# A change to a kernel

A Trainium2 kernel in Tile. Each change is traced through the code before it is run; then its result is given, and at the end why.

## The inputs

From the reference program:

~~~python
D_MODEL = 1024
BATCH = 1
SEQ = 1024
DEPTH = 1
GLA_HEADS = 4
GLA_DK = 64
GLA_DV = 128
GLA_RANK = 16
GLA_TAU = 16.0
GLA_CHUNK = 64
SGU_GROUPS = 4
SGU_DC = 128
SGU_CHUNK = 128
D_FF = 4 * D_MODEL
EPS = 1e-6
GLA_QK = GLA_HEADS * GLA_DK
GLA_V = GLA_HEADS * GLA_DV
SGU_W = SGU_GROUPS * SGU_DC
D_MIX = GLA_V + SGU_W
IN_SIZES = (GLA_QK, GLA_QK, GLA_V, GLA_V, GLA_RANK, GLA_RANK, SGU_W, SGU_W)
D_IN = GLA_QK * 2 + GLA_V * 2 + GLA_RANK * 2 + SGU_W * 2
SPLIT_POINTS = (GLA_QK, 2 * GLA_QK, 2 * GLA_QK + GLA_V, 2 * GLA_QK + 2 * GLA_V,
                2 * GLA_QK + 2 * GLA_V + GLA_RANK, 2 * GLA_QK + 2 * GLA_V + 2 * GLA_RANK,
                2 * GLA_QK + 2 * GLA_V + 2 * GLA_RANK + SGU_W)
_first_inputs = first_inputs
_narrow_inputs = first_inputs
D_MIX_2 = 2 * D_MODEL
D_SSM = D_MIX_2 // 2
SSM_HEAD_DIM = 64
SSM_HEADS = D_SSM // SSM_HEAD_DIM
SSM_GROUPS = 2
SSM_HEADS_PER_GROUP = SSM_HEADS // SSM_GROUPS
D_STATE = 128
D_CONV = 5
CHUNK = 128
def setup_inputs(seed=0):
    out = dict(first_inputs(seed))
    for name, value in second_inputs(seed + 1).items():
        if name != "x":
            out[name + "_2"] = value
    for name, value in third_inputs(seed + 2).items():
        if name != "x":
            out[name + "_3"] = value
    return out
def setup_inputs(seed=0):
    import zlib
    import numpy as np
    out = dict(_drawn_inputs(seed))
    spreads = {}
    factors = {}
    for name, (base, spread) in spreads.items():
        noise = np.random.default_rng([zlib.crc32(name.encode()), seed]).standard_normal(out[name].shape)
        drawn = base * np.exp(spread * noise) if base else spread * noise
        out[name] = __import__('jax').numpy.asarray(drawn.astype(out[name].dtype))
    for name, factor in factors.items():
        out[name] = (out[name] * factor).astype(out[name].dtype)
    return out
~~~

## The kernel

This version passes the check below. Parts that the changes do not touch are left out, as marked.

~~~python
import math
from contextlib import ExitStack
import numpy as np
import concourse.bass as bass
import concourse.tile as tile
from concourse import mybir
from concourse._compat import with_exitstack
from concourse.masks import make_identity
F32 = mybir.dt.float32
F32R = mybir.dt.float32r
BF16 = mybir.dt.bfloat16
U8 = mybir.dt.uint8
I32 = mybir.dt.int32
AF = mybir.ActivationFunctionType
OP = mybir.AluOpType
AX = mybir.AxisListType
PSUM = bass.MemoryType.PSUM
DRAM = bass.MemoryType.DRAM
S = 1024
NT = 8
ROW_BUFS = 34
LOW = 2000
A = 3
MAN = ('PE', 'DVE', 'Activation', 'Pool')
PCOLS = {}
_n = 0
for _name, _w in (
    ("nm", 8), ("ba", 4), ("glag", 4), ("sgug", 4), ("nmlp", 8),
    ("leg", 8), ("leb", 8), ("cw2", 60), ("cb2", 12), ("subln", 1), ("ssg", 8),
    ("ln3", 8), ("cw3", 248), ("cb3", 8), ("cng", 8), ("cnb", 8), ("bpw", 8), ("lb", 16),
    ("on", 8), ("peg", 8),
):
    PCOLS[_name] = (_n, _w)
    _n += _w
NPCOL = _n
class Kern:
    def __init__(self, ctx, tc, a):
# ... lines 38 to 41 left out
        self.cst = e(tc.tile_pool(name="cst", bufs=1))
        self.big = e(tc.tile_pool(name="big", bufs=2))
        self.rows = e(tc.tile_pool(name="rows", bufs=ROW_BUFS))
        self.sm = e(tc.tile_pool(name="sm", bufs=2))
        self.ps = e(tc.tile_pool(name="ps", bufs=2, space=PSUM))
        self.dr = e(tc.tile_pool(name="dr", bufs=1, space=DRAM))
        c = self.cst
        self.pv = c.tile([128, NPCOL], F32, name="pv")
        self.ident = c.tile([128, 128], F32, name="ident")
        make_identity(nc, self.ident)
    def consts(self):
        self.nc.sync.dma_start(self.pv, self.a["params"])
    def row(self, dt=F32, name="r", shape=(128, 1024)):
        return self.rows.tile(list(shape), dt, name=name, tag="row")
    def mm(self, shape=(128, 1024)):
        return self.ps.tile(list(shape), F32, name="mm", tag="mm")
    def tp(self, shape=(128, 4, 128)):
        return self.ps.tile(list(shape), F32, name="tp", tag="tp")
    def ax(self, shape=(128, 4, 128)):
        return self.ps.tile(list(shape), F32, name="ax", tag="ax")
    def small(self, shape, name, dt=F32, bufs=2):
        return self.sm.tile(list(shape), dt, name=name, tag=name, bufs=bufs)
    def p(self, name, i=0, n=1):
        o, w = PCOLS[name]
        return self.pv[:, o + i:o + i + n]
    def dram(self, name, shape, dt=F32):
        return self.dr.tile(list(shape), dt, name=name, tag=name)
    def bcast_row(self, name, n, off=0, dst=None):
        src = self.a[name]
        if dst is None:
            dst = self.row(name="bc_" + name)[:, :n]
        self.nc.sync.dma_start(dst, bass.AP(tensor=src.tensor, offset=src.offset + off, ap=[[0, 128], [1, n]]))
        return dst
    def weights(self, src, shape):
        nc = self.nc
        low = nc.gpsimd if self.pool_low else nc.vector
        raw = self.big.tile([128, 2048], F32, name="wraw", tag="wraw")
        nc.sync.dma_start(raw, src)
        hi = self.big.tile([128, 2048], F32R, name="whi", tag="whi")
        lo = self.big.tile([128, 2048], F32R, name="wlo", tag="wlo")
        for s in (slice(0, 1024), slice(1024, 2048)):
            nc.scalar.copy(hi[:, s], raw[:, s])
            low.tensor_sub(lo[:, s], raw[:, s], hi[:, s].bitcast(F32))
        v = lambda t: t.rearrange("p (k c) -> p k c", k=shape[0])
        return v(hi), v(lo)
    def mm3(self, out, lhs, rhs, first=True, last=True):
        t = self.nc.tensor
        t.matmul(out, lhs[0], rhs[0], start=first, stop=False)
        t.matmul(out, lhs[0], rhs[1], start=False, stop=False)
        t.matmul(out, lhs[1], rhs[0], start=False, stop=last)
    def proj_t(self, w, j, hT, m=128):
        out = self.mm((m, 1024))
        nk = len(hT)
        for h in range(2):
            for k in range(nk):
                s = slice(h * 512, h * 512 + 512)
                c = slice(j * m, j * m + m)
                self.mm3(out[:, s], (w[0][:, k, c], w[1][:, k, c]), (hT[k][0][:, s], hT[k][1][:, s]),
                         k == 0, k == nk - 1)
        return out
    def proj_t2(self, w, hT, mid=None):
        out = [self.mm(), self.mm()]
        for h in range(2):
            if h and mid:
                mid()
            s = slice(h * 512, h * 512 + 512)
            for j in range(2):
                c = slice(j * 128, j * 128 + 128)
                for k in range(8):
                    self.mm3(out[j][:, s], (w[0][:, k, c], w[1][:, k, c]), (hT[k][0][:, s], hT[k][1][:, s]), k == 0, k == 7)
        return out
    def proj_n(self, w, hT, toks, n, out=None):
        if out is None:
            out = self.mm((128, len(toks), n))
        nk = len(hT)
        for i, t in enumerate(toks):
            s = slice(t * 128, t * 128 + 128)
            for k in range(nk):
                self.mm3(out[:, i], (hT[k][0][:, s], hT[k][1][:, s]), (w[0][:, k], w[1][:, k]),
                         k == 0, k == nk - 1)
        return out
    def split(self, src, name="h", pool=False):
        hi, lo = self.row(F32R, name + "h"), self.row(F32R, name + "l")
        self.nc.scalar.copy(hi, src)
        (self.nc.gpsimd if pool else self.nc.vector).tensor_sub(lo, src, hi.bitcast(F32))
        return hi, lo
    def rsqrt(self, ssq, shape, scale, eps, name="rs"):
        nc = self.nc
        if len(shape) > 2:
            r = self.row(name=name, shape=[128, 3] + shape[1:])
            v, y, t = r[:, 0], r[:, 1], r[:, 2]
        else:
            v, y, t = (self.small(shape, name + x) for x in "vyt")
        k, d = 0.703952253, 1.0 + 3.1e-7
        nc.vector.tensor_scalar(v, ssq, scale, eps, op0=OP.mult, op1=OP.add)
        nc.vector.tensor_scalar(y.bitcast(I32), v.bitcast(I32), 1, None, op0=OP.logical_shift_right)
        nc.vector.tensor_scalar(y.bitcast(I32), y.bitcast(I32), -1, 0x5F1FFFF9, op0=OP.mult, op1=OP.add)
        for c, e in ((-1.0, 2.38924456), (-0.5 * k ** 3 * d, 1.5 * k * d)):
            nc.vector.tensor_mul(t, y, y)
            nc.vector.scalar_tensor_tensor(t, t, c, v, op0=OP.mult, op1=OP.mult)
            nc.vector.scalar_tensor_tensor(y, t, e, y, op0=OP.add, op1=OP.mult)
        return y
    def rms_rows(self, X, t0, eps, out=None, n=2):
        rs = self.rms_stats(X, t0, eps, n)
        for i in range(n):
            self.nc.vector.tensor_scalar((out or X)[t0 + i], X[t0 + i], rs[:, i:i + 1], None, op0=OP.mult)
    def rms_stats(self, X, t0, eps, n=2):
        ssq = self.small([128, n], f"ssq{n}r", bufs=4)
        for i in range(n):
            self.nc.scalar.activation(self.sm.tile([128, 1024], BF16, name="junk", tag="cb"), X[t0 + i], AF.Square, accum_out=ssq[:, i:i + 1])
        return self.rsqrt(ssq, [128, n], 1.0 / 1024, eps, f"rs{n}r")
    def ln_stats(self, X, t0, eps, sums):
        m = self.small([128, 2], "lnm", bufs=4)
        self.nc.vector.tensor_scalar(m, sums, -1.0 / 1024, None, op0=OP.mult)
        ssq = self.small([128, 2], "ssq2r", bufs=4)
        for i in range(2):
            self.nc.scalar.activation(self.sm.tile([128, 1024], BF16, name="junk", tag="cb"), X[t0 + i], AF.Square, bias=m[:, i:i + 1], accum_out=ssq[:, i:i + 1])
        return m, self.rsqrt(ssq, [128, 2], 1.0 / 1024, eps, "rs2r")
    def new_hT(self):
        return [(self.row(F32R, "hTh"), self.row(F32R, "hTl")) for _ in range(8)]
# ... lines 162 to 180 left out
    def load_rows(self, src, ts=range(8)):
        X = []
        for t in ts:
            r = self.row(name="X")
            self.nc.sync.dma_start(r, src[t * 128:t * 128 + 128])
            X.append(r)
        return X
    def out_add(self, X, mixT, wname, g0, banks=False):
# ... lines 189 to 194 left out
                        self.proj_n(w, mixT, (t,), 512, p)
                        x = X[t][:, c * 512:c * 512 + 512]
                        self.nc.vector.tensor_add(x, p[:, 0], x)
                    continue
                p = self.proj_n(w, mixT, (t0, t0 + 1), 512)
                for i in range(2):
                    x = X[t0 + i][:, c * 512:c * 512 + 512]
                    self.nc.vector.tensor_add(x, p[:, i], x)
    def out_last(self, X, mixT, wname, done, pre, sums=None):
        w = [self.weights(self.a[wname + "_l"][i], (2, 1024)) for i in range(2)]
        for ts, ks in ((range(4), range(4)), (range(4, 8), range(2)), (range(4, 8), range(2, 4))):
            for t in ts:
                p = self.mm()
                for c in range(2):
                    s = slice(c * 512, c * 512 + 512)
                    for k in ks:
                        m = mixT[k]
                        tc = slice(t * 128, t * 128 + 128)
                        self.mm3(p[:, s], (m[0][:, tc], m[1][:, tc]), (w[k // 2][0][:, k % 2, s], w[k // 2][1][:, k % 2, s]),
                                 k == ks[0], k == ks[-1])
                if ks[-1] == 3 and sums is not None:
                    self.nc.vector.scalar_tensor_tensor(X[t], p, 0.0, X[t], op0=OP.add, op1=OP.add, accum_out=sums[:, t:t + 1])
                else:
                    self.nc.vector.tensor_add(X[t], p, X[t])
                if ks[-1] == 3:
                    with self.tc.high_priority():
                        done(t)
            if ks[-1] == 1:
                self.first = pre()
    def mix_load(self, d, k0):
        out = []
        for k in range(4):
            r = self.row(name="mixr")
            self.nc.sync.dma_start(r, d[k0 + k])
            out.append(r)
        return out
    def mix_rows(self, d, k0):
        return [self.split(r, "mx") for r in self.mix_load(d, k0)]
    def gate2(self, p, out):
        t = self.row(name="gt")
        self.nc.scalar.activation(t, p, AF.Tanh, scale=0.5)
        self.nc.vector.scalar_tensor_tensor(out, t, 1.0, p, op0=OP.add, op1=OP.mult)
def block(f):
    def g(K, X):
        with K.tc.tile_pool(name=f.__name__, bufs=1) as K.blk:
            return f(K, X)
    return g
@block
def block1(K, X):
    nc, a = K.nc, K.a
    hT = K.new_hT()
    mixd = K.dram("mixd1", [8, 128, 1024])
    gated = K.dram("gated1", [4, 128, 1024])
    kd, qd = K.dram("kd1", [4, 64, 1024]), K.dram("qd1", [4, 64, 1024])
    vd = K.dram("vd1", [4, 128, 8, 128])
    X, wv = [], []
    for g in range(2):
        X += K.load_rows(a["x"], range(4 * g, 4 * g + 4))
        if not g:
            K.consts()
        wv.append(K.weights(a["w_in1"][8 + g], (8, 256)))
    for q in range(2):
        for t0 in (4 * q, 4 * q + 2):
            K.rms_rows(X, t0, 1e-6)
        K.turn(hT, q, X, "nm")
        for g in range(2):
            p = K.proj_n(wv[g], hT, range(q * 4, q * 4 + 4), 256)
            r = K.row(name="v", shape=(128, 4, 2, 128))
            nc.scalar.copy(r.rearrange("p a b c -> p (a b c)"), p.rearrange("p a b -> p (a b)"))
            for j in range(2):
                nc.sync.dma_start(vd[2 * g + j][:, q * 4:q * 4 + 4], r[:, :, j])
    waf = K.blk.tile([128, 8, 32], F32, name="waf")
    nc.sync.dma_start(waf, a["w_a1"])
    wah, wal = (K.blk.tile([128, 8, 32], F32R, name=n) for n in ("wah", "wal"))
    nc.scalar.copy(wah, waf)
    nc.vector.tensor_sub(wal, waf, wah.bitcast(F32))
    p = K.proj_t((wah, wal), 0, hT, 32)
    aT = K.blk.tile([32, 1024], F32, name="aT")
    nc.scalar.copy(aT, p)
    w2 = K.blk.tile([32, 4, 128], F32, name="w2a")
    nc.gpsimd.memset(w2, 0.0)
    nc.sync.dma_start(w2[0:16, :, 0:64], a["w_a2f"])
    nc.sync.dma_start(w2[16:32, :, 64:128], a["w_a2b"])
    scm = K.blk.tile([128, 1024], BF16, name="scm")
    nc.gpsimd.memset(scm, 1.0)
    scm3 = scm.rearrange("p (n c) -> p n c", c=64)
    nc.gpsimd.memset(scm3[0:64, :, 0:1], 0.0)
    nc.gpsimd.memset(scm3[64:128, :, 63:64], 0.0)
    jp = K.row(name="jp", shape=(128, 128))
    nc.gpsimd.iota(jp, pattern=[[1, 128]], base=0, channel_multiplier=-1, allow_small_or_imprecise_dtypes=True)
    mk = K.blk.tile([128, 2, 128], U8, name="mk1")
    nc.vector.tensor_scalar(mk[:, 0], jp, 0.0, None, op0=OP.is_ge)
    nc.vector.tensor_scalar(mk[:, 1], jp, 0.0, None, op0=OP.is_lt)
    nc.vector.memset(mk[0:64, 0, 64:128], 0)
    nc.vector.memset(mk[64:128, 1, 0:64], 0)
    hg = K.small([128, 4], "hglag", bufs=1)
    nc.vector.tensor_scalar(hg, K.p("glag", 0, 4), 0.5, None, op0=OP.mult)
    for dst, gi, sc in ((kd, 6, 1.0), (qd, 7, 0.125)):
        w = K.weights(a["w_in1"][gi], (8, 256))
        for j in range(2):
            p = K.proj_t(w, j, hT)
            r = K.row(name="kq")
            nc.scalar.activation(r, p, AF.Copy, scale=sc)
            nc.sync.dma_start(dst[2 * j:2 * j + 2].rearrange("h d t -> (h d) t"), r)
    v3 = lambda t: t.rearrange("p (n c) -> p n c", c=64)
    def decays(h):
        e, m = K.row(name="le"), K.row(name="lm")
        for s in range(2):
            sl = slice(s * 512, s * 512 + 512)
            p = K.ax((128, 512))
            nc.tensor.matmul(p, w2[:, h], aT[:, sl], start=True, stop=True)
            nc.scalar.activation(e[:, sl], p, AF.Abs, bias=K.p("ba", h))
            nc.vector.tensor_scalar(m[:, sl], p, K.p("ba", h), 0.0, op0=OP.add, op1=OP.min)
        nc.scalar.activation(e, e, AF.Exp, scale=-1.0)
        nc.scalar.activation(e, e, AF.Ln, bias=1.0)
        nc.vector.tensor_sub(m, m, e)
        c = K.row(name="cum")
        nc.vector.tensor_tensor_scan(c[0:64], scm[0:64], m[0:64], 0.0, op0=OP.mult, op1=OP.add)
        nc.vector.tensor_tensor_scan(c[64:128, ::-1], scm[64:128, ::-1], m[64:128, ::-1], 0.0, op0=OP.mult, op1=OP.add)
        return c
    def gla_load(h):
        kk, qq, V = K.row(name="kk"), K.row(name="qq"), K.row(name="V", shape=(128, 8, 128))
        for u in range(2):
            nc.sync.dma_start(kk[64 * u:64 * u + 64], kd[h])
            nc.sync.dma_start(qq[64 * u:64 * u + 64], qd[h])
        nc.sync.dma_start(V, vd[h])
        return kk, qq, V
    def gla_prep(c, kk, qq):
        c3 = v3(c)
        cm, cl, dec = (K.small([128, 16], n) for n in ("cm", "cl", "dec"))
        nc.vector.tensor_copy(cm[0:64], c3[0:64, :, 32])
        nc.vector.tensor_copy(cm[64:128], c3[64:128, :, 31])
        nc.vector.tensor_copy(cl[0:64], c3[0:64, :, 63])
        nc.vector.tensor_copy(cl[64:128], c3[64:128, :, 0])
        nc.scalar.activation(dec, cl, AF.Exp, scale=1.0 / 16)
        qi, ki, kl = (K.row(name=n) for n in ("qi", "ki", "kl"))
        nc.vector.tensor_tensor(v3(kl), c3, cl[:, :, None].to_broadcast([128, 16, 64]), op=OP.subtract)
        nc.scalar.activation(kl, kl, AF.Exp, scale=-1.0 / 16)
        nc.vector.tensor_mul(kl, kl, kk)
        nc.vector.tensor_tensor(v3(qi), c3, cm[:, :, None].to_broadcast([128, 16, 64]), op=OP.subtract)
        nc.scalar.activation(ki, qi, AF.Exp, scale=-1.0 / 16)
        nc.vector.tensor_mul(ki, ki, kk)
        nc.scalar.activation(qi, qi, AF.Exp, scale=1.0 / 16)
        nc.vector.tensor_mul(qi, qi, qq)
        nc.scalar.activation(c, c, AF.Exp, scale=1.0 / 16)
        nc.gpsimd.tensor_mul(c, c, qq)
        return dec, qi, ki, kl
    def gla(h, qb, V, dec, qi, ki, kl):
        kn = K.row(name="kn", shape=(128, 8, 128))
        for half in range(2):
            p = K.tp()
            for i in range(4):
                t = half * 4 + i
                nc.tensor.transpose(p[:, i], kl[:, t * 128:t * 128 + 128], K.ident)
            nc.scalar.copy(kn[:, half * 4:half * 4 + 4], p)
        kv = [K.row(name="kv", shape=(128, 8, 128)) for _ in range(2)]
        for q in range(2):
            for u in range(2):
                p = K.ax()
                pr = slice(64 * u, 64 * u + 64)
                for i in range(4):
                    t = q * 4 + i
                    nc.tensor.matmul(p[:, i], kn[pr, t], V[pr, t], start=True, stop=True)
                nc.scalar.copy(kv[q][:, u::2], p)
        AT = K.row(name="AT", shape=(128, 8, 128))
        nc.gpsimd.memset(AT, 0.0)
        for half in range(2):
            for dr in range(2):
                p = K.ax()
                for i in range(4):
                    s = slice((half * 4 + i) * 128, (half * 4 + i) * 128 + 128)
                    pr = slice(64 * dr, 64 * dr + 64)
                    nc.tensor.matmul(p[:, i], ki[pr, s], qi[pr, s], start=True, stop=True)
                nc.vector.copy_predicated(AT[:, half * 4:half * 4 + 4], mk[:, dr:dr + 1].to_broadcast([128, 4, 128]), p)
        Si = [K.row(name="Si", shape=(128, 8, 128)) for _ in range(2)]
        at = lambda L, n: L[n // 8][:, n % 8]
        nc.gpsimd.memset(at(Si, 0)[0:64], 0.0)
        nc.gpsimd.memset(at(Si, 15)[64:128], 0.0)
        for n in range(15):
            f, b = slice(0, 64), slice(64, 128)
            m = 15 - n
            nc.vector.scalar_tensor_tensor(at(Si, n + 1)[f], at(Si, n)[f], dec[f, n:n + 1], at(kv, n)[f], op0=OP.mult, op1=OP.add)
            nc.vector.scalar_tensor_tensor(at(Si, m - 1)[b], at(Si, m)[b], dec[b, m:m + 1], at(kv, m)[b], op0=OP.mult, op1=OP.add)
        on = K.row(name="on", shape=(128, 8, 128))
        for half in range(2):
            p = K.ax()
            for i in range(4):
                t = half * 4 + i
                nc.tensor.matmul(p[:, i], AT[:, t], V[:, t], start=True, stop=False, skip_group_check=True)
                for u in range(2):
                    n = 2 * t + u
                    nc.tensor.matmul(p[64 * u:64 * u + 64, i], qb[:, n * 64:n * 64 + 64], at(Si, n), start=False, stop=True, skip_group_check=True)
            nc.scalar.copy(on[:, half * 4:half * 4 + 4], p)
        sq = K.row(name="osq", shape=(128, 8, 128))
        nc.gpsimd.tensor_mul(sq, on, on)
        ssq = K.small([128, 8], "ssq8")
        nc.vector.tensor_reduce(ssq, sq, axis=AX.X, op=OP.add)
        rs = K.rsqrt(ssq, [128, 8], 1.0 / 128, 1e-6, "rs8")
        nc.vector.tensor_tensor(on, on, rs[:, :, None].to_broadcast([128, 8, 128]), op=OP.mult)
        return on
    def gla_out(h, on):
        gt = K.row(name="gl")
        nc.sync.dma_start(gt, gated[h])
        for half in range(2):
            p = K.tp()
            for i in range(4):
                nc.tensor.transpose(p[:, i], on[:, half * 4 + i], K.ident)
            s = slice(half * 512, half * 512 + 512)
            nc.vector.scalar_tensor_tensor(gt[:, s], p.rearrange("p a b -> p (a b)"), hg[:, h:h + 1], gt[:, s], op0=OP.mult, op1=OP.mult)
        return gt
    def gates(g):
        w = K.weights(a["w_in1"][4 + g], (8, 256))
        for j in range(2):
            p = K.proj_t(w, j, hT)
            r = K.row(name="g1")
            K.gate2(p, r)
            nc.sync.dma_start(gated[2 * g + j], r)
    wsT = K.blk.tile([128, 4, 128], F32, name="wsT")
    nc.sync.dma_start(wsT, a["wsT"])
    bsB = K.blk.tile([128, 4, 128], F32, name="bsB")
    K.bcast_row("bs", 512, dst=bsB.rearrange("p a b -> p (a b)"))
    sv = [K.row(name="sv", shape=(128, 2, 512)) for _ in range(4)]
    def sgu_v(g):
        w = K.weights(a["w_in1"][g], (8, 256))
        for q in range(2):
            p = K.proj_n(w, hT, range(q * 4, q * 4 + 4), 256)
            for i in range(2):
                nc.scalar.activation(sv[q * 2 + i][:, :, g * 256:g * 256 + 256], p[:, 2 * i:2 * i + 2], AF.Gelu)
    def sgu_norm():
        for r in range(4):
            f = sv[r].rearrange("p a (g c) -> p (a g) c", g=4)
            sq = K.row(name="svsq", shape=(128, 8, 128))
            nc.gpsimd.tensor_mul(sq, f, f)
            ssq = K.small([128, 8], "ssq8")
            nc.vector.tensor_reduce(ssq, sq, axis=AX.X, op=OP.add)
            rs = K.rsqrt(ssq, [128, 8], 1.0 / 128, 1e-6, "rs8")
            nc.vector.tensor_tensor(f, f, rs[:, :, None].to_broadcast([128, 8, 128]), op=OP.mult)
    def sgu(n):
        w = K.weights(a["w_in1"][2 + n], (8, 256))
        for j in range(2):
            g = 2 * n + j
            p = K.proj_t(w, j, hT)
            su = K.row(name="su")
            nc.scalar.activation(su, p, AF.Gelu)
            mx = K.row(name="sgu")
            for h in range(2):
                p = K.ax()
                for i in range(4):
                    t = h * 4 + i
                    nc.tensor.matmul(p[:, i], sv[t // 2][:, t % 2, g * 128:g * 128 + 128], wsT[:, g], start=True, stop=True)
                o = mx[:, h * 512:h * 512 + 512]
                nc.vector.scalar_tensor_tensor(o.rearrange("p (a b) -> p a b", a=4), p, K.p("sgug", g),
                                               bsB[:, g:g + 1].to_broadcast([128, 4, 128]), op0=OP.mult, op1=OP.add)
            nc.gpsimd.tensor_mul(mx, mx, su)
            nc.sync.dma_start(mixd[4 + g], mx)
    C, L, o, mix = [None] * 4, [None] * 4, [None] * 4, []
    def start(h):
        C[h] = decays(h)
        L[h] = gla_load(h)
    def run(h):
        P = gla_prep(C[h], *L[h][:2])
        o[h] = gla(h, C[h], L[h][2], *P)
        C[h] = L[h] = None
    def end(h):
        mix.append(gla_out(h, o[h]))
        o[h] = None
    start(0)
    gates(0)
    run(0)
    start(1)
    sgu_v(0)
    end(0)
    run(1)
    start(2)
    sgu_v(1)
    sgu_norm()
    end(1)
    run(2)
    gates(1)
    start(3)
    end(2)
    sgu(0)
    run(3)
    sgu(1)
    X = K.load_rows(a["x"])
    end(3)
    K.out_add(X, [K.split(m, "mx") for m in mix], "w_out1", 0)
    mix = K.mix_rows(mixd, 4)
    xn = {}
    def done(t):
        if t == 5:
            K.turn(hT, 0, [xn[i] for i in range(4)], "nmlp")
        if t % 2:
            for i in (t - 1, t):
                xn[i] = K.row(name="xn")
            K.rms_rows(X, t - 1, 1e-6, xn)
    def mlp1(u):
        return K.weights(a["w_mlp1"][u], (8, 256))
    del hT
    hT = K.new_hT()
    K.out_last(X, mix, "w_out1", done, lambda: mlp1(0))
    K.dbg("x_mix", X)
    del mix
    for g in range(8):
        h1 = []
        for u in range(2):
            w = mlp1(2 * g + u) if g + u else K.first
            first = K.proj_t2(w, hT, lambda: K.turn(hT, 1, [xn.pop(i, None) for i in range(8)], "nmlp")) if g + u == 0 else None
            for j in range(2):
                p = first[j] if first else K.proj_t(w, j, hT)
                r, s = K.row(name="mr"), K.row(name="ms")
                hi, lo = K.row(F32R, "m1h"), K.row(F32R, "m1l")
                nc.scalar.activation(r, p, AF.Relu)
                nc.vector.scalar_tensor_tensor(s, p, 0.0, r, op0=OP.max, op1=OP.mult)
                nc.scalar.activation(hi, r, AF.Square)
                nc.vector.tensor_sub(lo, s, hi.bitcast(F32))
                h1.append((hi, lo))
        if g < 7:
            K.out_add(X, h1, "w_mlp2", g, banks=True)
    del hT
    return X, h1
ALPHA = 2.0 ** 0.25
LAM_INIT = 0.8 - 0.6 * math.exp(0.0)
def token_sums(K, sq, ones):
    p = K.ax((128, 8, 1))
    for t in range(8):
        K.nc.tensor.matmul(p[:, t], sq[:, t * 128:t * 128 + 128], ones[:, 0:1], start=True, stop=True)
    return p[:, :, 0]
def spread(K, f, hf):
    p = K.ax()
    for j in range(4):
        K.nc.tensor.matmul(p[:, j], f[:, hf * 4 + j:hf * 4 + j + 1].to_broadcast([128, 128]), K.ident, start=True, stop=True)
    return p.rearrange("p a b -> p (a b)")
@block
def block2(K, X):
    nc, a = K.nc, K.a
    X, h1 = X
    hd = K.dram("hd", [8, 128, 1024])
    gB = K.bcast_row("final_norm_g", 1024)
    gA, bA = K.bcast_row("ln_emb_g", 1024), K.bcast_row("ln_emb_b", 1024)
    nc.gpsimd.tensor_scalar(gA, gA, ALPHA, None, op0=OP.mult)
    nc.gpsimd.tensor_scalar(bA, bA, ALPHA, None, op0=OP.mult)
    sums = K.blk.tile([128, 8], F32, name="sums")
    hT = K.new_hT()
    def done(t):
        if t == 5:
            K.turn(hT, 0, X, "leg", "leb")
        if t % 2:
            rs = K.rms_stats(X, t - 1, 1e-6)
            for i in range(2):
                x = X[t - 1 + i]
                nc.vector.scalar_tensor_tensor(x, x, rs[:, i:i + 1], gB, op0=OP.mult, op1=OP.mult, accum_out=sums[:, t - 1 + i:t + i])
            m, rs = K.ln_stats(X, t - 1, 1e-5, sums[:, t - 1:t + 1])
            for i in range(2):
                x = X[t - 1 + i]
                nc.vector.tensor_scalar(x, x, m[:, i:i + 1], rs[:, i:i + 1], op0=OP.add, op1=OP.mult)
    K.out_last(X, h1, "w_mlp2", done, lambda: K.weights(a["w_xbc"][4], (8, 256)))
    del h1
    def second():
        K.turn(hT, 1, X, "leg", "leb")
        for t in range(8):
            nc.gpsimd.tensor_mul(X[t], X[t], gA)
            nc.gpsimd.tensor_add(X[t], X[t], bA)
            nc.sync.dma_start(hd[t], X[t])
    xd = K.dram("xd", [8, 128, 1024])
    cwh = K.blk.tile([128, 72], F32, name="cwh")
    nc.vector.tensor_scalar(cwh[:, 0:60], K.p("cw2", 0, 60), 0.5, None, op0=OP.mult)
    nc.vector.tensor_scalar(cwh[:, 60:72], K.p("cb2", 0, 12), 0.5, None, op0=OP.mult)
    BT, CT, xT = [], [], []
    BN = [K.row(name="BN", shape=(128, 4, 2, 128)) for _ in range(2)]
    for g in (4, 5, 0, 1, 2, 3):
        w = K.weights(a["w_xbc"][g], (8, 256)) if g != 4 else K.first
        first = K.proj_t2(w, hT, second) if g == 4 else None
        for j in range(2):
            blk = 2 * g + j
            p = first[j] if first else K.proj_t(w, j, hT)
            wc = lambda i: cwh[:, blk * 5 + i:blk * 5 + i + 1]
            r = K.row(name="cv")
            nc.scalar.activation(r, p, AF.Identity, scale=wc(2), bias=cwh[:, 60 + blk:61 + blk])
            for i, o in ((0, -2), (1, -1), (3, 1), (4, 2)):
                dst = slice(max(0, -o), 1024 - max(0, o))
                src = slice(max(0, o), 1024 - max(0, -o))
                nc.vector.scalar_tensor_tensor(r[:, dst], p[:, src], wc(i), r[:, dst], op0=OP.mult, op1=OP.add)
            t = K.row(name="cvt")
            nc.scalar.activation(t, r, AF.Tanh)
            nc.vector.scalar_tensor_tensor(r, t, 1.0, r, op0=OP.add, op1=OP.mult)
            (BT if blk in (8, 9) else CT if blk > 9 else xT).append(r)
        if g == 4:
            for c2 in range(4):
                p = K.tp((128, 2, 2, 128))
                for u in range(2):
                    c = 2 * c2 + u
                    for gg in range(2):
                        nc.tensor.transpose(p[:, u, gg], BT[gg][:, c * 128:c * 128 + 128], K.ident)
                nc.scalar.copy(BN[c2 // 2][:, (c2 % 2) * 2:(c2 % 2) * 2 + 2], p)
        if g in (1, 3):
            for c2 in range(4):
                xr = K.row(name="xnat", shape=(128, 2, 512))
                for u in range(2):
                    c = 2 * c2 + u
                    p = K.tp()
                    for b in range(4):
                        nc.tensor.transpose(p[:, b], xT[b][:, c * 128:c * 128 + 128], K.ident)
                    nc.scalar.copy(xr[:, u], p.rearrange("p a b -> p (a b)"))
                    nc.sync.dma_start(xd[c][:, (g // 2) * 512:(g // 2) * 512 + 512], xr[:, u])
            xT = []
    bn = lambda c, g: BN[c // 4][:, c % 4, g]
    sb = lambda n: K.blk.tile([128, 8, 32], F32, name=n)
    dt, acs, dec, wst, eac = sb("dt"), sb("acs"), sb("dec"), sb("wst"), sb("eac")
    waf = K.blk.tile([128, 8, 32], F32, name="waf")
    nc.sync.dma_start(waf, a["w_dt"])
    wah, wal = (K.blk.tile([128, 8, 32], F32R, name=n) for n in ("wah", "wal"))
    nc.scalar.copy(wah, waf)
    nc.vector.tensor_sub(wal, waf, wah.bitcast(F32))
    p = K.proj_t((wah, wal), 0, hT, 32)
    dtT = K.row(name="dtT")
    nc.scalar.copy(dtT[0:32], p)
    p = K.ax((128, 8, 32))
    for t in range(8):
        nc.tensor.transpose(p[:, t], dtT[0:32, t * 128:t * 128 + 128], K.ident[0:32, 0:32])
    pb = K.blk.tile([128, 32 + 32 + 16], F32, name="pb")
    K.bcast_row("dt_bias", 32, dst=pb[:, 0:32])
    K.bcast_row("A_log", 32, dst=pb[:, 32:64])
    K.bcast_row("D_skip", 16, dst=pb[:, 64:80])
    f2 = lambda n: K.row(name=n, shape=(128, 8, 32))
    u, q2, s2 = f2("dtu"), f2("dtq"), f2("dts")
    nc.vector.tensor_tensor(dt, p, pb[:, None, 0:32].to_broadcast([128, 8, 32]), op=OP.add)
    nc.scalar.activation(u, dt, AF.Abs)
    nc.scalar.activation(u, u, AF.Exp, scale=-1.0)
    nc.vector.tensor_scalar(q2, u, 2.0, None, op0=OP.add)
    nc.vector.reciprocal(q2, q2)
    nc.vector.tensor_mul(u, u, q2)
    nc.vector.tensor_mul(q2, u, u)
    nc.vector.tensor_scalar(s2, q2, 1.0 / 19, None, op0=OP.mult)
    for n in range(8, 0, -1):
        nc.vector.scalar_tensor_tensor(s2, s2, 1.0 / (2 * n + 1), q2, op0=OP.add, op1=OP.mult)
    nc.vector.scalar_tensor_tensor(s2, s2, 1.0, u, op0=OP.add, op1=OP.mult)
    nc.vector.tensor_scalar(dt, dt, 0.0, None, op0=OP.max)
    nc.vector.scalar_tensor_tensor(dt, s2, 2.0, dt, op0=OP.mult, op1=OP.add)
    nc.scalar.activation(pb[:, 32:64], pb[:, 32:64], AF.Exp)
    nc.vector.tensor_scalar(pb[:, 32:64], pb[:, 32:64], -1.0, None, op0=OP.mult)
    dta = f2("dta")
    nc.vector.tensor_tensor(dta, dt, pb[:, None, 32:64].to_broadcast([128, 8, 32]), op=OP.mult)
    jp = K.row(name="jp", shape=(128, 128))
    nc.gpsimd.iota(jp, pattern=[[1, 128]], base=0, channel_multiplier=-1, allow_small_or_imprecise_dtypes=True)
    tri = K.blk.tile([128, 2, 128], F32, name="tri")
    nc.vector.tensor_scalar(tri[:, 0], jp, 0.0, None, op0=OP.is_ge)
    nc.vector.tensor_scalar(tri[:, 1], jp, 0.0, None, op0=OP.is_le)
    ones = K.blk.tile([128, 128], F32, name="ones")
    nc.gpsimd.memset(ones, 1.0)
    p = K.ax((128, 8, 32))
    for d in range(2):
        nc.tensor.matmul(p[:, :, d * 16:d * 16 + 16], tri[:, d], dta[:, :, d * 16:d * 16 + 16], start=True, stop=True)
    nc.vector.tensor_copy(acs, p)
    p = K.ax((128, 8, 32))
    nc.tensor.matmul(p, ones, dta, start=True, stop=True)
    nc.scalar.activation(dec, p, AF.Exp)
    nc.vector.tensor_tensor(wst, p, acs, op=OP.subtract)
    nc.scalar.activation(wst, wst, AF.Exp)
    nc.vector.tensor_mul(wst, wst, dt)
    nc.scalar.activation(eac, acs, AF.Exp)
    acsT = K.row(name="acsT")
    for h in range(2):
        p = K.tp()
        for i in range(4):
            nc.tensor.transpose(p[:32, i], acs[:, h * 4 + i], K.ident)
        nc.scalar.copy(acsT[:32, h * 512:h * 512 + 512], p[:32].rearrange("p a b -> p (a b)"))
    acsd = K.dram("acsd", [32, 1024])
    nc.sync.dma_start(acsd, acsT[:32])
    std = [K.dram(f"std{d}", [8, 128, 1024]) for d in range(2)]
    hv = lambda r: r.rearrange("p (h e) -> p h e", h=16)
    bc16 = lambda v, c, d: v[:, c, d * 16:d * 16 + 16][:, :, None].to_broadcast([128, 16, 64])
    st = [None, None]
    def state_step(n):
        for d in range(2):
            c = n if d == 0 else 7 - n
            x = K.row(name="x1")
            nc.sync.dma_start(x, xd[c])
            nc.gpsimd.tensor_tensor(hv(x), hv(x), bc16(wst, c, d), op=OP.mult)
            s = K.row(name="st")
            if n:
                nc.vector.tensor_tensor(hv(s), hv(st[d]), bc16(dec, c, d), op=OP.mult)
            for g in range(2):
                gs = slice(g * 512, g * 512 + 512)
# ... lines 679 to 686 left out
    sg = K.blk.tile([128, 1], F32, name="sgl")
# ... lines 688 to 690 left out
    lam = K.blk.tile([128, 2], F32, name="lam")
# ... lines 692 to 694 left out
    nlam = K.blk.tile([128, 1], F32, name="nlam")
    nc.vector.scalar_tensor_tensor(nlam, lam[:, 1:2], -LAM_INIT, lam[:, 0:1], op0=OP.add, op1=OP.subtract)
    dist = K.blk.tile([128, 1920], mybir.dt.float16, name="dist")
# ... lines 698 to 705 left out
    def z_group(g):
        w = K.weights(a["w_z"][g], (8, 256))
        for q in range(2):
            p = K.proj_n(w, hT, range(q * 4, q * 4 + 4), 256)
            r = K.row(name="z", shape=(128, 4, 256))
            K.gate2(p.rearrange("p a b -> p (a b)"), r.rearrange("p a b -> p (a b)"))
            nc.sync.dma_start(zd[q * 4:q * 4 + 4].rearrange("t p c -> p t c")[:, :, g * 256:g * 256 + 256], r)
# ... lines 713 to 742 left out
    ssg = K.blk.tile([128, 8], F32, name="ssg")
    nc.vector.tensor_scalar(ssg, K.p("ssg", 0, 8), 0.5, None, op0=OP.mult)
    def ssd_chunk(c):
# ... lines 746 to 756 left out
        for d in range(2):
            xx = K.row(name="xdt")
            nc.gpsimd.tensor_tensor(hv(xx), hv(x), bc16(dt, c, d), op=OP.mult)
            xw.append(xx)
        y = x
        nc.gpsimd.tensor_tensor(hv(y), hv(x), pb[:, 64:80][:, :, None].to_broadcast([128, 16, 64]), op=OP.mult)
# ... lines 763 to 775 left out
        for g in range(2):
            M = []
            for d in range(2):
                R = K.row(name="R", shape=(128, 8, 128))
# ... lines 780 to 785 left out
                nc.vector.tensor_tensor(R, R, cb[:, d, g:g + 1].to_broadcast([128, 8, 128]), op=OP.mult)
                M.append(R)
            p = K.ax((128, 512))
            for j in range(8):
# ... lines 790 to 814 left out
    def load_ops(h):
        out, raw, parts = [], [], []
        def loads():
            for r in range(2):
                if h:
                    t = K.big.tile([128, 2, 1024], F32, name="qk", tag="wlo")
                    f = [t[:, 0], t[:, 1]]
                else:
                    f = [K.row(name="qk") for _ in range(2)]
                for i, d in enumerate((qd, kd)):
                    for u in range(2):
                        nc.sync.dma_start(f[i][64 * u:64 * u + 64], d[h][64 * r:64 * r + 64])
                raw.append(f)
        def query(r):
            q = K.row(F32R, "Q")
            nc.scalar.copy(q, raw[r][0])
            nc.gpsimd.tensor_sub(q[64:128], raw[r][0][64:128], q[64:128].bitcast(F32))
            out.append((q,))
        def key(r):
            out[r] += K.split(raw[r][1], "K", pool=True)
        def value():
            v = K.row(name="vv", shape=(128, 8, 128))
            nc.sync.dma_start(v, vd[h])
            out.append(v)
        return out, [loads] + [lambda g=g, r=r: g(r) for r in range(2) for g in (query, key)] + [value]
    for c in range(8):
# ... lines 841 to 849 left out
    def scores(i, r):
        h, qt = divmod(i, 8)
        q, kh, kl = ops[h][r]
        p = K.mm()
        ql = q[:, qt * 128:qt * 128 + 128]
        for s in range(2):
            ks = slice(s * 512, s * 512 + 512)
            nc.tensor.matmul(p[:, ks], ql, kh[:, ks], start=True, stop=False)
            nc.tensor.matmul(p[:, ks], ql, kl[:, ks], start=False, stop=True)
        S[i, r] = p
    def least(i, r):
        h, qt = divmod(i, 8)
        p = S.pop((i, r))
        e = K.row(name="sc")
        mn = K.small([128, 1], f"mn{r}", bufs=4)
        nc.vector.tensor_tensor_reduce(e, p, dist[:, 896 - qt * 128:1920 - qt * 128], scale=2.0 ** -(h + 1), scalar=3.0e38,
                                       op0=OP.add, op1=OP.min, accum_out=mn)
        E.setdefault(i, []).append((e, mn))
    def exps(i, r):
        h, qt = divmod(i, 8)
        e, mn = E[i][r]
        nc.scalar.activation(e, e, AF.Exp, scale=-1.0, bias=mn, accum_out=Zs[h][:, qt, r:r + 1])
    def combine(i):
        h, qt = divmod(i, 8)
        e0, e1 = (x[0] for x in E.pop(i))
        Z = K.small([128, 1], "Z", bufs=4)
        nc.vector.reciprocal(Z, Zs[h][:, qt, 1:2])
# ... lines 877 to 887 left out
    def turn(i, s):
        if i % 2 == 0 and s == 0:
            wT[i // 2] = K.big.tile([128, 8, 256], F32, name="wT", tag="whi")
        p = K.tp()
        for b in range(4):
            kt = s * 4 + b
            nc.tensor.transpose(p[:, b], W[i][:, kt * 128:kt * 128 + 128], K.ident)
        if s:
            del W[i]
        nc.scalar.copy(wT[i // 2][:, s * 4:s * 4 + 4, i % 2 * 128:i % 2 * 128 + 128], p)
    def values(n, s):
        h = n // 4
        if s == 0:
            pv[n] = K.ax((128, 256))
        for kt in range(s * 4, s * 4 + 4):
            nc.tensor.matmul(pv[n], ops[h][2][:, kt], wT[n][:, kt], start=kt == 0, stop=kt == 7)
        if s:
            if n % 4 == 0:
                oT[h] = K.row(name="oT")
            nc.scalar.copy(oT[h][:, n % 4 * 256:n % 4 * 256 + 256], pv.pop(n))
            del wT[n]
    def head_end(h):
        zr = K.small([128, 8], "zr")
        nc.vector.reciprocal(zr, Zs[h][:, :, 0])
        o = oT.pop(h)
        sq = K.row(name="osq")
        nc.scalar.activation(sq, o, AF.Square)
        gt = K.row(name="ga")
        nc.sync.dma_start(gt, gd[h])
        yield
        p = token_sums(K, sq, ones)
# ... lines 919 to 925 left out
        for hf in range(2):
# ... lines 927 to 929 left out
            nc.vector.tensor_tensor(o[:, s], p, o[:, s], op=OP.mult)
        nc.gpsimd.tensor_mul(o, o, gt)
        nc.sync.dma_start(mixd[8 + h], o)
    W, Zs, oT, E, S, wT, pv, ends, mix = {}, {}, {}, {}, {}, {}, {}, [], []
    with K.tc.manual_schedule(engines={getattr(mybir.EngineType, e) for e in MAN}):
        scores(0, 0)
        for i in range(64 + A + 12):
            if i == 58:
                X = K.load_rows(hd.rearrange("t p c -> (t p) c"))
            if i == 64:
                mix0 = K.mix_load(mixd, 0)
            if i >= 66 and len(mix) < 4:
                mix.append(K.split(mix0[len(mix)], "mx"))
            live = i < 64
            t = i - A if 0 <= i - A < 64 else None
# ... lines 945 to 967 left out
            if parts:
                parts.pop(0)()
            for g in list(ends):
                if next(g, g) is g:
                    ends.remove(g)
            if (i - 3 - A) % 8 == 7 and 0 <= (i - 3 - A) // 8 < 8:
                h = (i - 3 - A) // 8
                del ops[h]
                ends.append(head_end(h))
    assert not ends
    K.out_add(X, mix, "w_out2", 0)
    for part in (1, 2):
        K.out_add(X, K.mix_rows(mixd, part * 4), "w_out2", part)
    return X, K.mix_rows(mixd, 12)
@block
def block3(K, X):
    nc, a = K.nc, K.a
    X, mix = X
    xd = K.dram("xd3", [8, 128, 1024])
    yd, cgd, hgd = (K.dram(n, [8, 128, 1024]) for n in ("yd3", "cgd3", "hgd3"))
    mixd = K.dram("mixd3", [8, 128, 1024])
    gB, bB = K.bcast_row("ln_g2", 1024), K.bcast_row("ln_b2", 1024)
    sums = K.blk.tile([128, 8], F32, name="sums3")
    hT = K.new_hT()
    def done(t):
        if t == 5:
            K.turn(hT, 0, X, "ln3")
        if t % 2:
            m, rs = K.ln_stats(X, t - 1, 1e-5, sums[:, t - 1:t + 1])
            for i in range(2):
                x = X[t - 1 + i]
                nc.vector.scalar_tensor_tensor(x, x, m[:, i:i + 1], gB, op0=OP.add, op1=OP.mult)
                nc.vector.scalar_tensor_tensor(x, x, rs[:, i:i + 1], bB, op0=OP.mult, op1=OP.add)
                nc.sync.dma_start(xd[t - 1 + i], x)
            K.rms_rows(X, t - 1, 1e-6)
    K.out_last(X, mix, "w_out2", done, lambda: K.weights(a["w_c"][0], (8, 256)), sums)
    del mix
    lbt = K.blk.tile([128, 4, 8], F32, name="lbt")
    l0, l1 = K.p("lb", 0, 8), K.p("lb", 8, 8)
# ... lines 1007 to 1014 left out
    ong = K.blk.tile([128, 8], F32, name="ong")
    nc.vector.tensor_scalar(ong, K.p("on", 0, 8), 0.25, None, op0=OP.mult)
    ctr = K.blk.tile([128, 128], F32, name="ctr")
    nc.vector.tensor_scalar(ctr, K.ident, 1.0 / 128, None, op0=OP.subtract)
    ones = K.blk.tile([128, 32], F32, name="ones3")
    nc.gpsimd.memset(ones, 1.0)
    lvm = K.blk.tile([128, 6, 512], U8, name="lvm")
    def level_masks():
        jx, js, jt = (K.row(name=n, shape=(128, 512)) for n in ("jx", "js", "jt"))
        for l in range(6):
            m = 1 << l
            nb = 64 // m
            nc.gpsimd.iota(jx.rearrange("p (a b c) -> p a b c", a=8, b=nb), pattern=[[0, 8], [2 * m, nb], [0, m]], base=0,
                           channel_multiplier=-1, allow_small_or_imprecise_dtypes=True)
            nc.vector.tensor_scalar(js, jx, 0.0, None, op0=OP.is_le)
            nc.vector.tensor_scalar(jt, jx, float(-m), None, op0=OP.is_gt)
            nc.vector.tensor_tensor(lvm[:, l], js, jt, op=OP.mult)
# ... lines 1032 to 1039 left out
        with K.tc.high_priority(offset=-LOW):
# ... lines 1041 to 1061 left out
    def gate_group(name, g, dst):
        w = K.weights(a[name][g], (8, 256))
        for j in range(2):
            p = K.proj_t(w, j, hT)
            r = K.row(name="g3")
            K.gate2(p, r)
            nc.sync.dma_start(dst[2 * g + j], r)
    def hgrn_v(g, w=None, qs=(0, 1)):
        w = w or K.weights(a["w_hi"][g], (8, 256))
        V = [K.row(name="v3", shape=(128, 4, 2, 128)) for q in qs]
        for q in qs:
            p = K.proj_n(w, hT, range(q * 4, q * 4 + 4), 256)
            nc.scalar.copy(V[q - qs[0]].rearrange("p a b c -> p (a b c)"), p.rearrange("p a b -> p (a b)"))
        return V
    def hgrn(h, V):
# ... lines 1077 to 1082 left out
        F, k, G = K.row(name="F"), K.row(name="k3"), K.row(name="G")
# ... lines 1084 to 1087 left out
        AT = K.row(name="AT3", shape=(128, 8, 128))
# ... lines 1089 to 1133 left out
        for n in range(1, 15):
            nc.vector.scalar_tensor_tensor(at(kv, n), at(kv, n - 1), F[:, n * 64 + 63:n * 64 + 64], at(kv, n), op0=OP.mult, op1=OP.add)
        on = K.row(name="on3", shape=(128, 8, 128))
        for half in range(2):
            p = K.ax()
            for i in range(4):
                t = half * 4 + i
                nc.tensor.matmul(p[:, i], AT[:, t], vt(t), start=True, stop=False, skip_group_check=True)
                for u in range(2):
                    n = 2 * t + u
                    if n:
                        nc.tensor.matmul(p[64 * u:64 * u + 64, i], q[:, n * 64:n * 64 + 64], at(kv, n - 1), start=False, stop=True, skip_group_check=True)
            nc.scalar.copy(on[:, half * 4:half * 4 + 4], p)
        sq = K.row(name="sq3", shape=(128, 8, 128))
        nc.gpsimd.tensor_mul(sq, on, on)
        ssq = K.small([128, 8], "ssq8")
        nc.vector.tensor_reduce(ssq, sq, axis=AX.X, op=OP.add)
        rs = K.rsqrt(ssq, [128, 8], 0.25 / 128, 1e-6, "rs8")
        nc.vector.tensor_tensor(on, on, rs[:, :, None].to_broadcast([128, 8, 128]), op=OP.mult)
        gt = K.row(name="gl3")
        nc.sync.dma_start(gt, hgd[h])
        mx = K.row(name="mx3")
        for half in range(2):
            p = K.tp()
            for i in range(4):
                nc.tensor.transpose(p[:, i], on[:, half * 4 + i], K.ident)
            s = slice(half * 512, half * 512 + 512)
            nc.vector.scalar_tensor_tensor(mx[:, s], p.rearrange("p a b -> p (a b)"), ong[:, h:h + 1], gt[:, s], op0=OP.mult, op1=OP.mult)
        nc.sync.dma_start(mixd[h], mx)
    V = [K.row(name="v3", shape=(128, 4, 2, 128))]
    def mid():
        w = K.weights(a["w_hi"][0], (8, 256))
        for i in range(2):
            p = K.ax((128, 2, 256))
            K.proj_n(w, hT, (2 * i, 2 * i + 1), 256, p)
            nc.scalar.copy(V[0][:, 2 * i:2 * i + 2].rearrange("p a b c -> p (a b c)"), p.rearrange("p a b -> p (a b)"))
        K.turn(hT, 1, X, "ln3")
        V.append(w)
    for g in range(4):
        y0 = conv_in(2 * g, None if g else mid)
        V = hgrn_v(g) if g else V[:1] + hgrn_v(0, V[1], (1,))
# ... lines 1175 to 1186 left out
    for j in range(8):
        r = K.row(name="yr")
        nc.sync.dma_start(r, yd[j])
        yT.append(K.split(r, "y"))
    X = []
    mixT = []
    for t in range(8):
        r = K.row(name="X")
        nc.sync.dma_start(r, xd[t])
        X.append(r)
    for g in range(4):
        w = K.weights(a["w_pw2"][g], (8, 256))
        for j in range(2):
            b = 2 * g + j
            p = K.proj_t(w, j, yT)
            r, gt = K.row(name="pw"), K.row(name="pwg")
            nc.sync.dma_start(gt, cgd[b])
            nc.scalar.activation(r, p, AF.Identity, scale=0.5, bias=K.p("bpw", b))
            nc.vector.scalar_tensor_tensor(r, r, 0.5, gt, op0=OP.mult, op1=OP.mult)
            nc.sync.dma_start(yd[b], r)
    for part in range(3):
        K.out_add(X, K.mix_rows(yd if part < 2 else mixd, (part % 2) * 4), "w_out3", part)
    mix = K.mix_rows(mixd, 4)
    del hT, yT, mixT
    hT = K.new_hT()
    xn = {}
    def done(t):
        if t == 5:
            K.turn(hT, 0, [xn[i] for i in range(4)], "peg")
        if t % 2:
            for i in (t - 1, t):
                xn[i] = K.row(name="xn")
            K.rms_rows(X, t - 1, 1e-6, xn)
    def pg(g):
        return K.weights(a["w_pg"][g], (8, 256))
    K.out_last(X, mix, "w_out3", done, lambda: pg(0))
    del mix
    wp, pT = [], []
    def gate(w, q):
        s = K.row(name="pgs", shape=(128, 4, 256))
        nc.scalar.activation(s, K.proj_n(w, hT, range(q * 4, q * 4 + 4), 256), AF.Sigmoid)
        return s
    def embed(p, t, cs):
        for k in range(2):
            K.mm3(p, (pT[k][0][:, t * 128:t * 128 + 128], pT[k][1][:, t * 128:t * 128 + 128]),
                  (wp[k][0][:, cs], wp[k][1][:, cs]), k == 0, k == 1)
    def add(s, g, q):
        cs = slice(g * 256, g * 256 + 256)
        p = K.mm((128, 4, 256))
        for i in range(4):
            embed(p[:, i], q * 4 + i, cs)
        nc.vector.tensor_mul(s, p, s)
        for i in range(4):
            x = X[q * 4 + i][:, cs]
            nc.gpsimd.tensor_add(x, x, s[:, i])
    w = [K.first, pg(1)]
    s = [gate(w[g], 0) for g in range(2)]
    K.turn(hT, 1, [xn.pop(i, None) for i in range(8)], "peg")
    for l, src in ((wp, "w_pp"), (pT, "pT")):
        r = K.big.tile([128, 2, 1024], F32, name="wpp", tag="wraw")
        nc.sync.dma_start(r, a[src].rearrange("k p c -> p k c"))
        for k in range(2):
            l.append(K.split(r[:, k], src))
    for g in range(2):
        add(s[g], g, 0)
# ... lines 1252 to 1255 left out
    gB = K.bcast_row("final_g3", 1024, dst=K.big.tile([128, 1024], F32, name="gB3", tag="wraw"))
# ... lines 1257 to 1273 left out
def _cols(w, order, n=256):
    w = w.reshape(8, 128, w.shape[-1])
    return np.ascontiguousarray(np.stack([w[:, :, c:c + n].transpose(1, 0, 2).reshape(128, 8 * n) for c in order]))
def _rows4(w):
    g = w.shape[0] // 512
    w = w.reshape(g, 4, 128, 2, 512)
    return np.ascontiguousarray(w.transpose(0, 3, 2, 1, 4).reshape(g, 2, 128, 2048))
def _rows2(w):
    return np.ascontiguousarray(w.reshape(2, 2, 128, 1024).transpose(0, 2, 1, 3).reshape(2, 128, 2048))
def _kcol(v):
    return v.reshape(-1, 128).T
def layout(i):
# ... lines 1286 to 1332 left out
    pc = {
# ... lines 1334 to 1345 left out
        "lb": np.concatenate([_kcol(i["lb_logits_3"][0]), _kcol(i["lb_logits_3"][1])], 1),
        "on": _kcol(i["onorm_g_3"][0]), "peg": _kcol(i["pe_norm_g_3"][0]),
    }
    o["params"] = np.ascontiguousarray(np.concatenate([pc[n] for n in PCOLS], 1))
    return o
@with_exitstack
def tile_three_blocks(ctx, tc, a):
    K = Kern(ctx, tc, a)
    K.dbg = lambda name, X: None
    X = block1(K, None)
    X = block2(K, X)
    block3(K, X)
def kernel(**inputs):
# ... lines 1359 to 1362 left out
    for name, v in layout(inputs).items():
        v = np.ascontiguousarray(v)
        arrays[f"in_{name}_dram"] = v
        a[name] = nc.dram_tensor(f"in_{name}_dram", v.shape, mybir.dt.from_np(v.dtype), kind="ExternalInput").ap()
    a["out"] = nc.dram_tensor("out_0_dram", (S, 1024), F32, kind="ExternalOutput").ap()
# ... lines 1368 to 1372 left out
~~~

## The check

Each version is built for the chip and then run in the instruction-level simulator with its race detector on. The run must end, and the outputs must be finite and agree with the reference within bounds. A version can fail by a data race, a semaphore race, a deadlock, NaN or inf, wrong values, a read of memory that it has not written, or a refusal by the build. The simulator fills memory that was never written with NaN and refuses most reads of bytes that still belong to an earlier tile. Tile gives a tile its slot at its first write; tiles of one tag take their slots in the order in which the code first writes them, while other ready work may be reordered; a deadlock over slots is found when the kernel is built. The race detector takes semaphore waits and drains, with what follows from them, as order. Queue order serves between TensorE's matmuls and transposes, except in the row-tile case below; on another engine it does not order a compute instruction's write after an earlier compute instruction's read, whatever the distance. It also counts as data races, when nothing orders them, two engines on one PSUM bank and 32-partition quadrant, reads included; two matmuls from different row tiles of one tiling mode into one bank and quadrant; and two Pool instructions in which different Q7 cores both read or both write the same 16 partitions, the cores being counted from each operand's start partition. A wait on an engine's compute instruction covers its earlier compute instructions. Most reads of SBUF or PSUM bytes last written under another tensor's name are refused, padding included.

## Change 1, to the kernel above

~~~diff
--- before.py
+++ after.py
@@ -392,9 +392,7 @@
         rs = K.rsqrt(ssq, [128, 8], 1.0 / 128, 1e-6, "rs8")
         nc.vector.tensor_tensor(on, on, rs[:, :, None].to_broadcast([128, 8, 128]), op=OP.mult)
         return on
-    def gla_out(h, on):
-        gt = K.row(name="gl")
-        nc.sync.dma_start(gt, gated[h])
+    def gla_out(h, on, gt):
         for half in range(2):
             p = K.tp()
             for i in range(4):
@@ -448,30 +446,36 @@
             nc.gpsimd.tensor_mul(mx, mx, su)
             nc.sync.dma_start(mixd[4 + g], mx)
     C, L, o, mix = [None] * 4, [None] * 4, [None] * 4, []
-    def start(h):
+    def decay(h):
         C[h] = decays(h)
+    def load(h):
         L[h] = gla_load(h)
     def run(h):
         P = gla_prep(C[h], *L[h][:2])
-        o[h] = gla(h, C[h], L[h][2], *P)
+        o[h] = gla(h, C[h], L[h][2], *P), K.row(name="gl")
+        nc.sync.dma_start(o[h][1], gated[h])
         C[h] = L[h] = None
     def end(h):
-        mix.append(gla_out(h, o[h]))
+        mix.append(gla_out(h, *o[h]))
         o[h] = None
-    start(0)
+    decay(0)
+    load(0)
+    decay(1)
     gates(0)
     run(0)
-    start(1)
+    load(1)
     sgu_v(0)
     end(0)
+    decay(2)
     run(1)
-    start(2)
+    load(2)
     sgu_v(1)
     sgu_norm()
     end(1)
     run(2)
     gates(1)
-    start(3)
+    decay(3)
+    load(3)
     end(2)
     sgu(0)
     run(3)
~~~

### Trace

1. The diff, hunk by hunk.
   - `gla_out(h, on, gt)`: the gate row arrives as an argument. The lines `gt = K.row(name="gl")` and the DMA from `gated[h]` leave it.
   - `start(h)` splits into `decay(h)` (rows `le`, `lm`, `cum`; PSUM tag `ax`) and `load(h)` (rows `kk`, `qq`, `V`).
   - `run(h)` makes `o[h]` a pair, `gla(...)` and a row `gl`, then issues `nc.sync.dma_start(o[h][1], gated[h])`.
   - `end(h)` unpacks `*o[h]` into `gla_out`.
   - Sequence: `decay(1)` moves before `gates(0)`, `decay(2)` before `run(1)`, and `decay(3)` stays after `gates(1)`. The loads keep their places.
   - Touched: tag "row" (34 slots), PSUM tag `ax` (2 buffers), DRAM tile `gated1` [4,128,1024].

2. Python binding. In `o[h] = gla(h, C[h], L[h][2], *P), K.row(name="gl")` the right side is a tuple: `on` first, then the row. `o[h][1]` is that row, and `gla_out(h, *o[h])` receives `(h, on, gt)`. `mix.append` still gets `gt`, which `gla_out` returns. `C[h]` and `L[h]` are set before `run(h)` for every h: 0 by the opening pair; 1 by `decay(1)` and `load(1)`; 2 by `decay(2)` before `run(1)` and `load(2)` after it; 3 by the last pair. Names and shapes agree: `gl` is [128,1024] F32, as is `gated[h]`.

3. Are the inputs of the earlier decays ready? `decays` reads `w2`, `aT`, `scm` and `K.p("ba", h)`. All are written above `start(0)`: `nc.gpsimd.memset(w2, 0.0)` with its two DMAs, `nc.scalar.copy(aT, p)`, the `scm` memsets, and `K.consts()`. `decay(1)` and `decay(2)` therefore read written bytes. Their engines and operands are those of `decay(0)`.

4. Row slots: can a longer-lived `cum` exhaust the 34?
   - `hT` holds 16. `decay(0)` leaves `c` (17), `load(0)` makes 20, and `decay(1)` peaks at 23 and leaves 21.
   - `run(0)`: `kl`, `qi`, `ki` give 24; with `kk`, `qq` dead, 22. `kn` replaces `kl` (22 after a peak of 23), `kv` adds 2 (24), `kn` dies (23), `AT` 24, two `Si` after `qi`, `ki` die give 24, and `on` follows. Then `on`, `gl` and `c1` leave 19.
   - Before `run(1)`: `hT` 16, mix 1, `c`, `kk`, `qq`, `V` 4, `sv` 4, `c2` 1, so 26; `decay(2)` itself peaks at 28. The three prep rows give 29; the largest later sum stays at or under 31.
   - Before `run(3)`: 16 + mix 3 + `sv` 4 + 4 = 27; prep gives 30.
   The row `gl` is written after `sq` and `on`, as its first write comes in code order after `gla`, and it replaces a row that `end` used to take. During `sgu_v(1)` and `gates(1)` it adds one row at about 24 to 27. No first write of a row waits on a later one, so the 34 slots suffice.

5. PSUM. `decays` takes `K.ax((128, 512))` twice per call, each read by one Abs and one `tensor_scalar` before the next user. `gates` uses `mm`. Both readers of `p` are traced before the next `ax` tile, and the release has all its accessors. ScalarE and VectorE both read the same bank here, and Tile orders same-bank accesses of two engines within a tensor. Nothing new is held across calls.

6. The moved DMA: who writes `gated[h]` before `run(h)` reads it? The only writer is `gates(g)`: `nc.sync.dma_start(gated[2 * g + j], r)`, j = 0, 1. So `gates(0)` writes blocks 0 and 1, and `gates(1)` writes blocks 2 and 3.
   - h = 0: code order `gates(0)`, `run(0)`. Block 0 is written first, and the traced dependency makes the load wait on that DMA. Closed.
   - h = 1: `run(1)` comes after `gates(0)`; block 1 is written. Closed.
   - h = 2: code order after the change is `load(2)`, `sgu_v(1)`, `sgu_norm()`, `end(1)`, `run(2)`, `gates(1)`. The load of `gated[2]` stands in `run(2)`, before `gates(1)`.
   - h = 3: `gates(1)` precedes `run(3)`; block 3 is written.

7. Can h = 2 be rescued? Before the change the load of `gated[2]` sat in `gla_out`, called by `end(2)`, and `end(2)` follows `gates(1)`. Now the program asks for block 2 first and its first write second. Tile traces dependencies in program order, so the later store becomes a write after a read and waits for the load; it can never be placed ahead of it. `gated1` is a DRAM tile with `bufs=1`, its own tag, and no other initial write among the printed lines. Of its four blocks only 0 and 1 have been stored at that point. So all 128 × 1024 words of block 2 are read unwritten, on every schedule.

8. What follows downstream. `gl` for h = 2 holds the fill, and `gla_out` multiplies by it in `scalar_tensor_tensor(gt[:, s], ..., hg[:, h:h + 1], gt[:, s], ...)`. That result goes into `mix`, so NaN would reach `out_add` if the read itself were let through. The unwritten read precedes any NaN arithmetic.

9. Ordering hazards. The load and the later store of block 2 share the SyncE queue. The Trainium skill says DMAs on one queue are not ordered without a completion semaphore, but Tile gives the store a wait on the load as a traced pair. No race and no cycle arises: the load waits for a free row, and nothing before it waits on `gates(1)`.

10. Weighing. Bindings, decay inputs, row slots and PSUM close. The fault is the read of `gated[2]` in `run(2)` ahead of its only writer, certain on every schedule. Finite wrong values are not expected, since the block has no earlier content. The forecast is a failure by a read of memory never written, with NaN on the way as the other form it could be reported in.

Verdict before the run: it reads memory that it has not written, or goes out of bounds (chance of passing: 3 in 100).

### Result

The version produced NaN or inf.

~~~text
NonfiniteError: gated1_98 has 131072 nan elements, 100%
~~~

## Trying a fix

Steps 6 and 7 found this. `gated1_98` is the DRAM tile `gated1`; its 131072 NaN elements, 100%, are the 128 × 1024 words of `gated[2]`. The repair can store blocks 2 and 3 before `run(2)`, which moving `gates(1)` does while keeping the early load.

~~~diff
--- before.py
+++ after.py
@@ -473,6 +473,6 @@
     sgu_norm()
     end(1)
+    gates(1)
     run(2)
-    gates(1)
     decay(3)
     load(3)
~~~

Both stores of `gates(1)` now precede the loads of `gated[2]` and `gated[3]`, so each load waits for written data. `gates(1)` starts with about 26 rows live: `hT` 16, `mix` 2, `sv` 4 and four inputs of head 2. Each pass adds two short rows, about 30 at once, and they are released without `run(2)`. That run peaks near 31 of 34. The PSUM tags are unchanged, so a slot deadlock is a small risk. Chance of passing: 94 in 100.

The patched version passed the check.

The run confirms that with `gates(1)` ahead of `run(2)` the check passes and the build finds no deadlock; the patched version was not run on a chip. The patch cures the fault. It keeps the early decays and loads, but gives up having `gates(1)` between `run(2)` and `decay(3)`. Loading only `gated[2]` after `gates(1)` would have kept that order.

## Why change 1 failed

The deciding rule is that the first read of a DRAM block must follow its store in program order. It comes from the code and the check's stated NaN fill, since Tile takes dependencies in program order. Before the change the load stood in `gla_out`, and `end(2)` came after `gates(1)`, which protected block 2.

On a chip (not run) the load would bring in whatever DRAM held, and head 2 would be multiplied by it, so a chip is harmed too.

The trace in hindsight. The forecast was right on the event and its cause: step 6 decided it, and step 7 showed that no schedule could reverse the pair. The run reported it as NaN, the form step 10 put second ("NaN on the way as the other form"), not as a refused read.

The counts of step 4 hold: 16 rows of `hT`, 19 after `run(0)`, 26 before `run(1)`, and 30 in the prep of `run(3)`, all below 34.

The results settle that both builds ended, so the row and `ax` slots of steps 4 and 5 made no deadlock. The patched version keeps the early decays and showed no second fault.

To carry over. When a load from a DRAM scratch tile is moved earlier, list for every index which call stores that block and check that the call stands before the load in program order. Here `gates(1)` stored blocks 2 and 3 and stood between `run(2)` and `run(3)`, so three of the four heads were fine and only head 2 was not.
